# A change to a kernel

A Trainium2 kernel in Tile. Each change is traced through the code before it is run; then its result is given, and at the end why.

## The inputs

From the reference program:

~~~python
D_MODEL = 2048
BATCH = 1
SEQ = 256
DEPTH = 1
CHUNK = 64
N_MEM = 256
HG_WIDTH = D_MODEL // 2
HG_KDIM = 128
HG_HEADS = HG_WIDTH // HG_KDIM
HG_VDIM = HG_WIDTH // HG_HEADS
LRU_WIDTH = D_MODEL // 2
LRU_BLOCKS = 8
LRU_BLOCK = LRU_WIDTH // LRU_BLOCKS
CONV_WIDTH = 4
LRU_C = 8.0
XA_HEADS = 4
XA_HEAD_DIM = D_MODEL // XA_HEADS
D_FF = 256 * ((8 * D_MODEL // 3 + 255) // 256)
N_BRANCH = 2
IN_COLS = 4 * HG_WIDTH + 2 * LRU_WIDTH + N_BRANCH * D_MODEL
EPS = 1e-6
kernel_name = 'hybrid_hgrn2_rglru_gated_merge_macaron'
~~~

The reference program's inputs, by name, type and shape:

~~~text
x: float32 [1, 256, 2048]
mem: float32 [1, 256, 2048]
ffn1_norm: float32 [1, 2048]
ffn1_w_up: float32 [1, 2048, 11264]
ffn1_w_down: float32 [1, 5632, 2048]
mix_norm: float32 [1, 2048]
w_in: float32 [1, 2048, 10240]
b_gate: float32 [1, 2, 2048]
hgrn_lb_logits: float32 [2, 1024]
hgrn_norm: float32 [1, 1024]
conv_w: float32 [1, 4, 1024]
conv_b: float32 [1, 1024]
lru_wa: float32 [1, 8, 128, 128]
lru_ba: float32 [1, 1024]
lru_wx: float32 [1, 8, 128, 128]
lru_bx: float32 [1, 1024]
lru_lambda: float32 [1, 1024]
w_branch_a: float32 [1, 1024, 2048]
w_branch_b: float32 [1, 1024, 2048]
w_out: float32 [1, 2048, 2048]
xattn_norm: float32 [1, 2048]
mem_norm: float32 [1, 2048]
xattn_wq: float32 [1, 2048, 2048]
xattn_wkv: float32 [1, 2048, 4096]
xattn_wo: float32 [1, 2048, 2048]
ffn2_norm: float32 [1, 2048]
ffn2_w_up: float32 [1, 2048, 11264]
ffn2_w_down: float32 [1, 5632, 2048]
final_norm: float32 [2048]
~~~

## The kernel

This version passes the check below.

~~~python
from contextlib import ExitStack, contextmanager
from itertools import count
import concourse.bass as bass
import concourse.tile as tile
from concourse import mybir
from concourse._compat import with_exitstack
F32 = mybir.dt.float32
F32R = mybir.dt.float32r
ACT = mybir.ActivationFunctionType
ALU = mybir.AluOpType
P = 128
T = 256
D = 2048
KT = D // P
DFF = 5632
FT = DFF // P
NG = DFF // 512
EPS = 1e-6
HEADS = 4
HD = D // HEADS
LEVELS = [1, 2, 4, 8, 16, 32, 64]
BACC = {"dynamic_dma_scratch_size": 1024}
VEC = {}
_at = 0
for _name, _n in [
    ("ffn1_norm", 16), ("mix_norm", 16), ("xattn_norm", 16), ("mem_norm", 16),
    ("ffn2_norm", 16), ("hgrn_norm", 8), ("lb0", 8), ("lb1", 8), ("lam", 8), ("conv_w", 32),
    ("conv_b", 8), ("ba", 8), ("bx", 8),
    ("ident", P), ("masks", 64 * 5),
]:
    VEC[_name] = (_at, _n)
    _at += _n
NVEC = _at
PAD = 16
def ffn_order():
    out, down = [("plain", 0, p) for p in range(8)], [("down", 0, 1, c, 0) for c in range(4)]
    for g in range(1, NG):
        out += [(("mixed", "fast")[p % 2], g, p) for p in (0, 1, 2, 3, 5, 4, 7, 6)]
        if g > 2 and g % 2:
            down = [("down", g - 2, 2, c, b) for c in range(4) for b in (g - 2, g - 1)]
        n = 2 if g < 3 else 4
        out, down = out + down[:n], down[n:]
    return out + [("down", NG - 2, 2, c, b) for c in range(4) for b in (NG - 2, NG - 1)]
@with_exitstack
def block_kernel(ctx: ExitStack, tc: tile.TileContext, xT, xin, memT, vec, gfin, bgate, lruw, wu1, wd1, win, wv,
                 wg, wab, wout, wq, wk, wvm, wo, wu2, wd2, out_):
    nc = tc.nc
    pe, dve, act, sp = nc.tensor, nc.vector, nc.scalar, nc.sync
    def pool(name, bufs, **kw):
        return ctx.enter_context(tc.tile_pool(name=name, bufs=bufs, **kw))
    const = pool("const", 1)
    rawp = pool("raw", 3)
    hp = pool("h", 3)
    lp = pool("l", 3)
    slots = pool("slots", 24)
    small = pool("small", 2)
    psum = pool("psum", 8, space=bass.MemoryType.PSUM)
    scoped = {}
    @contextmanager
    def scope(**pools):
        with ExitStack() as inner:
            for name, bufs in pools.items():
                scoped[name] = inner.enter_context(tc.tile_pool(name=name, bufs=bufs, reuse_waits="tile"))
            yield
            scoped.clear()
    def slot(dt=F32, name="slot"):
        return slots.tile([P, 1024], dt, name=name, tag="slot")
    def t1(name="t1"):
        return scoped["tmp"].tile([P, T], F32, name=name, tag="t1")
    def bank(name="acc"):
        return psum.tile([P, 512], F32, name=name, tag="acc")
    vt = const.tile([P, NVEC], F32, name="vt")
    small_n = VEC["ident"][0]
    act.dma_start(vt[:, :small_n], vec[:, :small_n])
    def col(name, i=0, n=1):
        a = VEC[name][0] + i
        return vt[:, a:a + n]
    ones = const.tile([P, P], F32, name="ones")
    dve.memset(ones, 1.0)
    warm = bank("warm")
    for _ in range(12):
        pe.matmul(warm[:, :P], ones, ones, start=True, stop=True)
    eps = const.tile([P, 1], F32, name="eps")
    act.activation(eps, ones[:, :1], ACT.Copy, scale=EPS)
    xt = [const.tile([P, 4 * T], F32, name=f"x{q}") for q in range(4)]
    x = [xt[k // 4][:, (k % 4) * T:(k % 4 + 1) * T] for k in range(KT)]
    ident = col("ident", 0, P)
    def split(h, l, raw):
        act.activation(h, raw, ACT.Copy)
        dve.tensor_tensor(out=l, in0=raw, in1=h.bitcast(F32), op=ALU.subtract)
    def split_tiles():
        return hp.tile([P, 2048], F32R, name="h", tag="h"), lp.tile([P, 2048], F32R, name="l", tag="l")
    plan, ahead = [], []
    orders = dict.fromkeys(("ffn1", "ffn2"), ffn_order())
    def plan_ffn(name, wu, wd):
        for e in orders[name]:
            src = wd[e[4], e[3]] if e[0] == "down" else wu[e[1], e[2]]
            plan.append(((name,) + e, src, e[0] == "fast"))
    def plan_columns(name, w, which):
        plan.extend(((name, i), w[i], False) for i in which)
    def plan_rows(name, w, g):
        plan.extend(((name, g, kq), w[g, kq], False) for kq in range(w.shape[1]))
    plan_ffn("ffn1", wu1, wd1)
    for hf in range(2):
        for base in (8, 0):
            plan_columns("in", win, range(base + hf * 4, base + hf * 4 + 4))
        plan_rows("v", wv, hf)
        plan_columns("in", win, range(16 + hf * 4, 20 + hf * 4))
    for hf in range(2):
        for base in (24, 32):
            plan_columns("in", win, range(base + hf * 4, base + hf * 4 + 4))
    for name, w, n in (("gate", wg, 8), ("ab", wab, 8), ("out", wout, 4)):
        for g in range(n):
            plan_rows(name, w, g)
    plan_columns("q", wq, range(KT))
    plan_columns("k", wk, range(KT))
    for name, w in (("mv", wvm), ("o", wo)):
        for g in range(4):
            plan_rows(name, w, g)
    plan_ffn("ffn2", wu2, wd2)
    head, rest = [], {}
    planned = count()
    in_turn = ExitStack()
    def weights(*key):
        while plan and len(ahead) < 2:
            i = next(planned)
            k, src, fast = plan.pop(0)
            if i == 0:
                in_turn.enter_context(tc.manual_schedule(engines={sp.engine, act.engine, dve.engine}))
            if i < len(head):
                head[i]()
            ahead.append((k, prepare(src, fast, 4 if i < 4 else 1)))
            if i in rest:
                rest[i]()
            if i == 7:
                in_turn.close()
        k, w = ahead.pop(0)
        assert k == key, (k, key)
        return w
    def prepare(src, fast, cuts=1):
        raw = rawp.tile([P, 2048], F32, name="raw", tag="raw")
        n = 2048 // cuts
        if not fast:
            h, l = split_tiles()
            for a in range(0, 2048, n):
                sp.dma_start(raw[:, a:a + n], src[:, a:a + n])
                split(h[:, a:a + n], l[:, a:a + n], raw[:, a:a + n])
            return h, l
        sp.dma_start(raw, src)
        td = scoped["td"].tile([P, 2048], F32, name="td", tag="td")
        two = [v[:, a:a + 1024].rearrange("p (i n) -> p i n", i=2) for v, a in ((td, 0), (raw, 512))]
        dve.tensor_tensor(out=two[0], in0=raw[:, None, :512].broadcast_to([P, 2, 512]), in1=two[1], op=ALU.subtract)
        dve.tensor_tensor(out=td[:, 1024:1536], in0=raw[:, 1024:1536], in1=td[:, :512], op=ALU.subtract)
        dve.tensor_tensor(out=td[:, 1536:], in0=raw[:, 1536:], in1=td[:, 1024:1536], op=ALU.subtract)
        h, l = split_tiles()
        split(h[:, 512:], l[:, 512:], raw[:, 512:])
        th = hp.tile([P, 2048], F32R, name="h", tag="h")
        tl = scoped["tl"].tile([P, 2048], F32R, name="tl", tag="tl")
        for a in (0, 1024):
            split(th[:, a:a + 1024], tl[:, a:a + 1024], td[:, a:a + 1024])
        return (h, l), (th, tl)
    done = {}
    def product(xs, w, late=()):
        acc = bank()
        h, l = w
        def high(ks):
            for k in ks:
                pe.matmul(acc, h[:, k * P:(k + 1) * P], xs[k], start=k == 0, stop=False)
        def low(ks):
            for k in ks:
                done["product"] = pe.matmul(acc[:, :T], l[:, k * P:(k + 1) * P], xs[k][:, :T], start=False,
                                            stop=k == KT - 1).ins
        high(range(KT - 4))
        was_late = bool(late)
        if was_late:
            flush(late)
            low(range(KT - 4))
        high(range(KT - 4, KT))
        low(range(KT - 4 if was_late else 0, KT))
        return acc
    def rows_product(accs, xs, w, k0, first, last):
        terms = [(xs[k0 + j], t, j) for j in range(4) for t in range(2)]
        h, l = ([v[:, j * 512:(j + 1) * 512] for j in range(4)] for v in w)
        for x, t, j in terms:
            pe.matmul(accs[t], x[:, t * P:][:, :P], h[j], start=first and j == 0, stop=False)
            pe.matmul(accs[t], x[:, T + t * P:][:, :P], h[j], start=False, stop=False)
        for x, t, j in terms:
            done["product"] = pe.matmul(accs[t], x[:, t * P:][:, :P], l[j], start=False, stop=last and j == 3).ins
    def flush(late):
        while late:
            late.pop(0)()
    def summed(acc, out=None, by=None):
        lo = t1("lo")
        act.activation(lo, acc[:, T:], ACT.Copy)
        out = t1("sum") if out is None else out
        dve.tensor_tensor(out=out, in0=acc[:, :T], in1=lo, op=ALU.add)
        if by is not None:
            dve.tensor_tensor(out=out, in0=out, in1=by, op=ALU.mult)
        return out
    class Operands:
        def __init__(self):
            self.tiles = []
            self.cur = None
        def new(self):
            if len(self.tiles) % 2 == 0:
                self.cur = slot(F32R, "ops")
            t = self.cur[:, (len(self.tiles) % 2) * 512:][:, :512]
            self.tiles.append(t)
            return t
        def add(self, src, gain=None):
            t = self.new()
            if gain is None:
                act.activation(t[:, :T], src, ACT.Copy)
                dve.tensor_tensor(out=t[:, T:], in0=src, in1=t[:, :T].bitcast(F32), op=ALU.subtract)
            else:
                act.activation(t[:, :T], src, ACT.Copy, scale=gain)
                dve.scalar_tensor_tensor(out=t[:, T:], in0=src, scalar=gain, in1=t[:, :T].bitcast(F32),
                                         op0=ALU.mult, op1=ALU.subtract)
            return t
        def add_two(self, acc):
            a = self.new()
            self.new()
            ov = self.cur.rearrange("p (z s c) -> p z s c", z=2, s=2)
            av = acc.rearrange("p (z c) -> p z c", z=2)
            act.activation(ov[:, :, 0], av, ACT.Copy)
            dve.tensor_tensor(out=ov[:, :, 1], in0=av, in1=ov[:, :, 0].bitcast(F32), op=ALU.subtract)
    class Squares:
        def __init__(self):
            self.ss = None
        def add(self, src):
            if self.ss is None:
                self.ss = small.tile([P, T], F32, name="ss", tag="ss")
                act.activation(self.ss, src, ACT.Square)
            else:
                s = t1("sq")
                act.activation(s, src, ACT.Square)
                dve.tensor_tensor(out=self.ss, in0=self.ss, in1=s, op=ALU.add)
        def rstd(self):
            acc = bank()
            pe.matmul(acc[:, :T], ones, self.ss, start=True, stop=True)
            std = t1("std")
            act.activation(std, acc[:, :T], ACT.Sqrt, bias=eps, scale=1.0 / D)
            r = small.tile([P, T], F32, name="rstd", tag="rstd", bufs=3)
            dve.reciprocal(out=r, in_=std)
            return r
        def rstd_tokens(self):
            acc = bank()
            for t in range(2):
                pe.matmul(acc[:, t:t + 1], self.ss[:, t * P:(t + 1) * P], ones[:, :1], start=True, stop=True)
            std = small.tile([P, 2], F32, name="stdt", tag="stdt")
            act.activation(std, acc[:, :2], ACT.Sqrt, bias=eps, scale=1.0 / D)
            r = small.tile([P, 2], F32, name="rtok", tag="rtok")
            dve.reciprocal(out=r, in_=std)
            return r
    FFN_POOLS = dict(td=1, tl=1, ev=1, hd=1)
    class TokenSquares:
        def __init__(self):
            self.ss = small.tile([P, 8 + PAD], F32, name="sst", tag="sst")[:, :8]
        def add(self, c, ts=range(2)):
            for t in ts:
                name = "hd" if "hd" in scoped else "tmp2"
                junk = scoped[name].tile([P, 512], F32, name="junk", tag=name)
                act.activation(junk, xt[c][:, t * 512:(t + 1) * 512], ACT.Square,
                               accum_out=self.ss[:, t * 4 + c:t * 4 + c + 1])
        def rstd_tokens(self, ts=range(2)):
            std = small.tile([P, 2], F32, name="stdt", tag="stdt")
            r = small.tile([P, 2], F32, name="rtok", tag="rtok")
            a, n = ts[0], len(ts)
            s, q = std[:, a:a + n], r[:, a:a + n]
            dve.tensor_reduce(out=s, in_=self.ss[:, 4 * a:4 * (a + n)].rearrange("p (t c) -> p t c", t=n),
                              axis=mybir.AxisListType.X, op=ALU.add)
            act.activation(s, s, ACT.Sqrt, bias=eps, scale=1.0 / D)
            dve.reciprocal(out=q, in_=s)
            return r
    def by_feature(r):
        diag = t1("diag")
        for t in range(2):
            dve.tensor_scalar(out=diag[:, t * P:(t + 1) * P], in0=ident, scalar1=r[:, t:t + 1], scalar2=None,
                              op0=ALU.mult)
        acc = bank()
        pe.matmul(acc[:, :T], ones, diag, start=True, stop=True)
        o = small.tile([P, T], F32, name="rstd", tag="rstd", bufs=3)
        act.activation(o, acc[:, :T], ACT.Copy)
        return o
    def turned(tile, n=2):
        accs = [bank(), bank()]
        for m in range(4):
            for t in range(2):
                pe.transpose(accs[m // 2][:, m % 2 * T + t * P:][:, :P], tile[:, t * 512 + m * P:][:, :P], ident)
        return accs
    def normed(ops, c, gain):
        accs = turned(xt[c])
        for m in range(4):
            ops.add(accs[m // 2][:, m % 2 * T:][:, :T], col(gain, 4 * c + m))
    def operand_pairs(src, gain, q, xg, out):
        for a in src:
            i = len(out)
            g = xg[:, i * 512:(i + 1) * 512]
            for z in range(2):
                act.activation(g[:, z * T:][:, :T], a[:, z * T:(z + 1) * T], ACT.Copy,
                               scale=col(gain, 4 * q + 2 * i + z))
            h, l = slot(F32R, "xh"), slot(F32R, "xl")
            split(h[:, :512], l[:, :512], g)
            out.append((h, l))
        def sums():
            s = slot(name="xs")
            for i, (h, l) in enumerate(out):
                a = [xg[:, i * 512 + j * P:][:, :P] for j in range(4)]
                o = [s[:, i * 512 + j * P:][:, :P] for j in range(4)]
                n = 512 if i else 256
                for to, x, y, op in (((o[0], a[1], a[3], ALU.add), (o[1], o[0], a[0], ALU.subtract),
                                      (o[2], a[1], a[0], ALU.subtract), (o[3], a[2], o[1], ALU.subtract)) if i else
                                     ((o[0], a[0], a[1], ALU.subtract), (o[1], a[2], a[3], ALU.subtract))):
                    dve.tensor_tensor(out=to, in0=x, in1=y, op=op)
                split(h[:, 512:512 + n], l[:, 512:512 + n], s[:, i * 512:i * 512 + n])
        return sums
    def three(products):
        for acc, (ah, al), (bh, bl), start, _ in products:
            pe.matmul(acc, ah, bh, start=start, stop=False)
            pe.matmul(acc, al, bh, start=False, stop=False)
        for acc, (ah, al), (bh, bl), _, stop in products:
            pe.matmul(acc, ah, bl, start=False, stop=stop)
    def part(pair, i, n):
        return [v[:, i * n:(i + 1) * n] for v in pair]
    PRODUCTS = {
        "fast": [(0, 1, 0), (2, 3, 1), (7, 2, 2), (4, 4, 3), (6, 5, 4), (5, 6, 5), (3, 7, 6)],
        "mixed": [(0, 1, 1), (2, 3, 1), (1, 1, 6), (3, 3, 6), (1, 0, 3), (3, 2, 3), (4, 0, 2), (5, 2, 2)],
        "plain": [(0, 1, 0), (2, 3, 0), (1, 1, 3), (3, 3, 3), (0, 0, 1), (2, 2, 1), (1, 0, 2), (3, 2, 2)],
    }
    def ffn(name, pairs, sq, then, begin=(), sums=()):
        order = orders[name]
        uses = {}
        for e in order:
            if e[0] != "down":
                for i, (_, _, n) in enumerate(PRODUCTS[e[0]]):
                    uses.setdefault((e[1], n), []).append((e[2], i))
        hids, accs = {}, {}
        late = []
        rstd = None
        def activate(sg, gate, up, t):
            act.activation(sg, gate, ACT.Silu, scale=rstd[:, t:t + 1])
            dve.scalar_tensor_tensor(out=sg, in0=up, scalar=rstd[:, t:t + 1], in1=sg, op0=ALU.mult, op1=ALU.mult)
        def turn(g, hid):
            for y in range(2):
                acc = bank()
                for z in range(2):
                    for t in range(2):
                        pe.transpose(acc[:, z * T + t * P:][:, :P], hid[t][:, (2 * y + z) * P:][:, :P], ident)
                o = slot(F32R, "hidop")
                ov = o.rearrange("p (z s c) -> p z s c", z=2, s=2)
                av = acc.rearrange("p (z c) -> p z c", z=2)
                act.activation(ov[:, :, 0], av, ACT.Copy)
                dve.tensor_tensor(out=ov[:, :, 1], in0=av, in1=ov[:, :, 0].bitcast(F32), op=ALU.subtract)
                hids[2 * g + y] = o
        def tick():
            for i in range(len(late)):
                n, f = late.pop(0)
                if n > 1:
                    late.append((n - 1, f))
                else:
                    f()
        for at, e in enumerate(order):
            w = weights(name, *e)
            kind = e[0]
            following = order[at + 1][0] if at + 1 < len(order) else None
            if kind != "down":
                g, p = e[1:]
                fast = kind == "fast"
                products = []
                for i, (a, b, n) in enumerate(PRODUCTS[kind]):
                    u = uses[g, n]
                    if u[0] == (p, i):
                        accs[n] = bank()
                    products.append((accs[n], part(pairs[p], a, P), part(w[b // 4] if fast else w, b % 4, 512),
                                     u[0] == (p, i), u[-1] == (p, i)))
                three(products)
                last = at + 1 == len(order) or order[at + 1][1] != g or following == "down"
                if kind == "fast" and p == 7 or last:
                    if p == 7 or kind == "plain":
                        ev = scoped["ev"].tile([P, 2048], F32, name="ev", tag="ev")
                        e0, e1, e2, e3 = (ev[:, i * 512:(i + 1) * 512] for i in range(4))
                        if rstd is None:
                            rstd = sq.rstd_tokens()
                if kind == "fast" and p == 7:
                    act.activation(e0, accs[0], ACT.Copy)
                    dve.tensor_tensor(out=e1, in0=accs[5], in1=e0, op=ALU.add)
                    dve.tensor_tensor(out=e2, in0=accs[4], in1=e1, op=ALU.add)
                elif last:
                    if kind == "plain":
                        activate(e0, accs[0], accs[1], 0)
                        activate(e3, accs[3], accs[2], 1)
                    else:
                        for o, n, x in ((e0, 1, e0), (e1, 3, e1), (e1, 2, e1)):
                            dve.tensor_tensor(out=o, in0=accs[n], in1=x, op=ALU.add)
                        activate(e0, e0, e1, 0)
                        for o, n, x in ((e3, 6, e2), (e2, 3, e2)):
                            dve.tensor_tensor(out=o, in0=accs[n], in1=x, op=ALU.add)
                        activate(e3, e3, e2, 1)
                    late.append((4 if g else 2, lambda g=g, hid=(e0, e3): turn(g, hid)))
            else:
                first, n, c, block = e[1:]
                if block == first:
                    accs["down"] = [bank(), bank()]
                for t in range(2):
                    products = []
                    for k in range(4):
                        a = hids[2 * block + k // 2][:, k % 2 * 512:][:, :512]
                        products.append((accs["down"][t], (a[:, t * P:][:, :P], a[:, T + t * P:][:, :P]),
                                         part(w, k, 512), block == first and k == 0, block == first + n - 1 and k == 3))
                    three(products)
                    if block == first + n - 1:
                        o = xt[c][:, t * 512:(t + 1) * 512]
                        dve.scalar_tensor_tensor(out=o, in0=accs["down"][t], scalar=0.5, in1=o, op0=ALU.mult,
                                                 op1=ALU.add)
                        if block == NG - 1:
                            then(c, t)
            if sums and not begin:
                sums.pop(0)()
            flush(begin)
            tick()
    pairs1, sq1 = [], TokenSquares()
    xq, sums1 = {}, []
    def head_x(p):
        q = p // 2
        if p % 2 == 0:
            xq[q] = slot(name="xf"), slot(name="xg"), []
        src, xg, out = xq[q]
        a = p % 2 * 512
        sp.dma_start(src[:, a:a + 512], xT[:, p * 512:(p + 1) * 512])
        sums = operand_pairs([src[:, a:a + 512]], "ffn1_norm", q, xg, out)
        if p % 2:
            sums1.append(sums)
        pairs1.append(out[-1])
    def head_residual(i):
        for c in (2 * i, 2 * i + 1):
            for t in range(2):
                sp.dma_start(xt[c][:, t * 512:(t + 1) * 512], xin[t * P:(t + 1) * P, c * 512:(c + 1) * 512])
            sq1.add(c)
        if i:
            sp.dma_start(vt[:, small_n:NVEC], vec[:, small_n:])
    head += [lambda p=p: head_x(p) for p in range(8)]
    for i in range(2):
        rest[4 + i] = lambda i=i: head_residual(i)
    for q, i in enumerate((6, 8, 9, 11)):
        rest[i] = lambda q=q: sums1[q]()
    par = const.tile([P, 96], F32, name="par")
    lb, oml, c8, nc8 = (par[:, i * 8:(i + 1) * 8] for i in range(4))
    w = [par[:, 32 + i * 8:40 + i * 8] for i in range(8)]
    def parameters():
        l0, l1, lam = col("lb0", 0, 8), col("lb1", 0, 8), col("lam", 0, 8)
        dve.tensor_tensor(out=w[0], in0=l0, in1=l1, op=ALU.max)
        dve.tensor_tensor(out=w[1], in0=l0, in1=w[0], op=ALU.subtract)
        dve.tensor_tensor(out=w[2], in0=l1, in1=w[0], op=ALU.subtract)
        act.activation(w[1], w[1], ACT.Exp)
        act.activation(w[2], w[2], ACT.Exp)
        dve.tensor_tensor(out=w[2], in0=w[1], in1=w[2], op=ALU.add)
        dve.reciprocal(out=w[2], in_=w[2])
        dve.tensor_tensor(out=lb, in0=w[1], in1=w[2], op=ALU.mult)
        dve.tensor_scalar(out=oml, in0=lb, scalar1=-1.0, scalar2=1.0, op0=ALU.mult, op1=ALU.add)
        act.activation(w[3], lam, ACT.Abs)
        act.activation(w[3], w[3], ACT.Exp, scale=-1.0)
        dve.tensor_scalar(out=w[4], in0=w[3], scalar1=2.0, scalar2=None, op0=ALU.add)
        dve.reciprocal(out=w[4], in_=w[4])
        dve.tensor_tensor(out=w[4], in0=w[3], in1=w[4], op=ALU.mult)
        dve.tensor_tensor(out=w[5], in0=w[4], in1=w[4], op=ALU.mult)
        dve.tensor_scalar(out=w[6], in0=w[5], scalar1=1.0 / 19, scalar2=None, op0=ALU.mult)
        for k in range(8, 0, -1):
            dve.scalar_tensor_tensor(out=w[6], in0=w[6], scalar=1.0 / (2 * k + 1), in1=w[5],
                                     op0=ALU.add, op1=ALU.mult)
        dve.scalar_tensor_tensor(out=w[6], in0=w[6], scalar=1.0, in1=w[4], op0=ALU.add, op1=ALU.mult)
        dve.tensor_scalar(out=w[7], in0=lam, scalar1=0.0, scalar2=None, op0=ALU.min)
        dve.scalar_tensor_tensor(out=w[7], in0=w[6], scalar=-2.0, in1=w[7], op0=ALU.mult, op1=ALU.add)
        dve.tensor_scalar(out=c8, in0=w[7], scalar1=8.0, scalar2=None, op0=ALU.mult)
        dve.tensor_scalar(out=nc8, in0=w[7], scalar1=-8.0, scalar2=None, op0=ALU.mult)
    xs2, sq2 = Operands(), TokenSquares()
    late2 = []
    def to_mix(c, t):
        sq2.add(c, [t])
        if t == 0:
            return
        if c == 0:
            parameters()
        if c < 3:
            normed(xs2, c, "mix_norm")
        else:
            late2.append(lambda: normed(xs2, c, "mix_norm"))
    with scope(**FFN_POOLS):
        ffn("ffn1", pairs1, sq1, to_mix)
    middle = ExitStack()
    middle.enter_context(scope(tmp=8, tmp2=2, scores=1, extra=2))
    xs = xs2.tiles
    side = []
    def pump(n):
        while n > 0 and side:
            try:
                with tc.issue_after(done["product"]):
                    n -= n if next(side[0]) else 1
            except StopIteration:
                side.pop(0)
    def heads(t):
        return t.rearrange("p (h t) -> p h t", h=4)
    Q, F, G, XB, GB = ({} for _ in range(5))
    v = [scoped["extra"].tile([P, 1024], F32, name=f"v{t}", tag="extra") for t in range(2)]
    rs = {}
    def proj(i):
        acc = product(xs, weights("in", i), late2)
        if not rs:
            rs["t"] = sq2.rstd_tokens()
            rs["f"] = by_feature(rs["t"])
        return acc
    def unit_silu(to, base, i):
        hf, h = divmod(i, 4)
        if h == 0:
            to[hf] = slot(name="silu")
        s = summed(proj(base + i), by=rs["f"])
        o = heads(to[hf])[:, h]
        act.activation(o, s, ACT.Sigmoid)
        dve.tensor_tensor(out=o, in0=o, in1=s, op=ALU.mult)
    def unit_f(i):
        hf, h = divmod(i, 4)
        if h == 0:
            F[hf] = slot(name="f")
        s = summed(proj(8 + i), by=rs["f"])
        o = heads(F[hf])[:, h]
        act.activation(s, s, ACT.Sigmoid)
        dve.tensor_scalar(out=o, in0=s, scalar1=oml[:, i:i + 1], scalar2=lb[:, i:i + 1], op0=ALU.mult, op1=ALU.add)
    def unit_plain(to, base, i):
        hf, h = divmod(i, 4)
        if h == 0:
            to[hf] = slot(name="plain")
        summed(proj(base + i), out=heads(to[hf])[:, h], by=rs["f"])
    vacc = {}
    def unit_v(g, kq):
        if kq == 0:
            vacc[g] = [bank(), bank()]
        rows_product(vacc[g], xs, weights("v", g, kq), 4 * kq, kq == 0, kq == 3)
        if kq == 3:
            for t in range(2):
                act.activation(v[t][:, g * 512:(g + 1) * 512], vacc[g][t], ACT.Copy, scale=rs["t"][:, t:t + 1])
    gates = {}
    def unit_gate(g, kq):
        if kq == 0:
            vacc["gate", g] = [bank(), bank()]
            if g % 2 == 0:
                vacc["bias"] = slot(name="bgate")
                sp.dma_start(vacc["bias"], bgate[:, g * 512:(g + 2) * 512])
        accs = vacc["gate", g]
        rows_product(accs, xs, weights("gate", g, kq), 4 * kq, kq == 0, kq == 3)
        if kq == 3:
            o = gates[g] = slot(name="gate")
            for t in range(2):
                dve.scalar_tensor_tensor(out=o[:, t * 512:(t + 1) * 512], in0=accs[t], scalar=rs["t"][:, t:t + 1],
                                         in1=vacc["bias"][:, g % 2 * 512:][:, :512], op0=ALU.mult, op1=ALU.add)
            act.activation(o, o, ACT.Sigmoid)
    Y = {}
    def hgrn(hf):
        q, f = Q[hf], F[hf]
        kk = slot(name="k")
        dve.tensor_scalar(out=kk, in0=f, scalar1=-1.0, scalar2=1.0, op0=ALU.mult, op1=ALU.add)
        yield
        S = scoped["scores"].tile([P, 3 * 512], F32, name="S", tag="S")
        Sv = S.rearrange("p (g h t) -> p g h t", g=3, h=4)
        qv, kv = heads(q), heads(kk)
        for g in range(2):
            acc = bank()
            for h in range(4):
                pe.matmul(acc[:, h * P:(h + 1) * P], kv[:, h, g * P:(g + 1) * P], qv[:, h, g * P:(g + 1) * P],
                          start=True, stop=True)
            dve.tensor_tensor(out=Sv[:, g], in0=acc.rearrange("p (h t) -> p h t", h=4),
                              in1=ident[:, None, :].broadcast_to([P, 4, P]), op=ALU.mult)
            yield
        dve.tensor_tensor(out=q, in0=q, in1=f, op=ALU.mult)
        yield
        tots = slot(name="tots")
        tot, at = f, 0
        for li, n in enumerate(LEVELS):
            acc = bank()
            if n >= 32:
                for g in range(2):
                    for h in range(4):
                        i = g * 4 + h
                        for a in range(0, P, 2 * n):
                            s = g * P + a
                            pe.matmul(acc[a:a + n, i * n:(i + 1) * n], kv[:, h, s:s + n], qv[:, h, s + n:s + 2 * n],
                                      start=True, stop=True)
                for a in range(0, P, 2 * n):
                    act.activation(S[a:a + n, :1024].rearrange("p (i t) -> p i t", t=P)[:, :, a + n:a + 2 * n],
                                   acc[a:a + n, :8 * n].rearrange("p (i n) -> p i n", n=n), ACT.Copy)
                yield
            for g in range(2 if n < 32 else 0):
                for h in range(4):
                    i = g * 4 + h
                    r = qv[:, h, g * P:(g + 1) * P].rearrange("p (j two n) -> p j two n", two=2, n=n)[:, :, 1]
                    pe.matmul(acc[:, i * 64:(i + 1) * 64], kv[:, h, g * P:(g + 1) * P], r, start=True, stop=True)
            if n < 32:
                part = scoped["tmp2"].tile([P, 512], F32, name="part", tag="part")
                dve.tensor_tensor(out=part.rearrange("p (i t) -> p i t", i=8),
                                  in0=acc.rearrange("p (i t) -> p i t", i=8),
                                  in1=col("masks", li * 64, 64)[:, None, :].broadcast_to([P, 8, 64]), op=ALU.mult)
                yield
                to = S[:, :1024].rearrange("p (i two n) -> p i two n", two=2, n=n)[:, :, 1]
                dve.tensor_tensor(out=to, in0=to, in1=part.rearrange("p (i n) -> p i n", n=n), op=ALU.add)
                yield
            pairs = tot.rearrange("p (j two) -> p j two", two=2)
            for t, side_of, by in ((q, 1, 0), (kk, 0, 1)):
                o = t.rearrange("p (j two n) -> p j two n", two=2, n=n)[:, :, side_of]
                dve.tensor_tensor(out=o, in0=o, in1=pairs[:, :, by:by + 1].broadcast_to([P, 512 // n, n]), op=ALU.mult)
                yield
            if n < 64:
                new = tots[:, at:at + 512 // n]
                at += 512 // n
                dve.tensor_tensor(out=new, in0=pairs[:, :, 0], in1=pairs[:, :, 1], op=ALU.mult)
                tot = new
        acc = bank()
        for h in range(4):
            pe.matmul(acc[:, h * P:(h + 1) * P], kv[:, h, :P], qv[:, h, P:], start=True, stop=True)
        act.activation(S[:, 1024:], acc, ACT.Copy)
        yield True
        y = Y["a", hf] = slot(name="ya")
        for pair in range(2):
            os, squares = [], []
            for z in range(2):
                h = pair * 2 + z
                c = (hf * 4 + h) * P
                o = bank()
                pe.matmul(o[:, :T], v[0][:, c:c + P], Sv[:, ::2, h, :], start=True, stop=False)
                pe.matmul(o[:, P:T], v[1][:, c:c + P], Sv[:, 1, h, :], start=False, stop=True)
                os.append(o)
                s = t1("osq")
                act.activation(s, o[:, :T], ACT.Square)
                squares.append(s)
            yield True
            ss = bank()
            for z in range(2):
                pe.matmul(ss[:, z * T:(z + 1) * T], ones, squares[z], start=True, stop=True)
            std = scoped["tmp2"].tile([P, 512], F32, name="ostd", tag="part")
            act.activation(std, ss, ACT.Sqrt, bias=eps, scale=1.0 / P)
            yield
            for z in range(2):
                h = pair * 2 + z
                o = heads(y)[:, h]
                r = std[:, z * T:(z + 1) * T]
                dve.reciprocal(out=r, in_=r)
                dve.tensor_tensor(out=o, in0=os[z][:, :T], in1=r, op=ALU.mult)
                dve.scalar_tensor_tensor(out=o, in0=o, scalar=col("hgrn_norm", hf * 4 + h), in1=heads(G[hf])[:, h],
                                         op0=ALU.mult, op1=ALU.mult)
                yield
    def lru(hf):
        xb = heads(XB[hf])
        xc, r, i, a = slot(name="xc"), slot(name="r"), slot(name="i"), slot(name="a")
        lw = slot(name="lw")
        sp.dma_start(lw, lruw[:, hf * 1024:(hf + 1) * 1024])
        for n in range(4):
            b = hf * 4 + n
            o = heads(xc)[:, n]
            act.activation(o, xb[:, n], ACT.Identity, bias=col("conv_b", b), scale=col("conv_w", b))
            for j in range(1, 4):
                dve.scalar_tensor_tensor(out=o[:, j:], in0=xb[:, n, :T - j], scalar=col("conv_w", j * 8 + b),
                                         in1=o[:, j:], op0=ALU.mult, op1=ALU.add)
            yield
        yield True
        for to, wi, bias in ((r, 0, "ba"), (i, 4, "bx")):
            for n in range(4):
                if n % 2 == 0:
                    acc = bank()
                o = acc[:, n % 2 * T:][:, :T]
                pe.matmul(o, lw[:, (wi + n) * P:(wi + n + 1) * P], heads(xc)[:, n], start=True, stop=True)
                act.activation(heads(to)[:, n], o, ACT.Sigmoid, bias=col(bias, hf * 4 + n))
        for n in range(4):
            b = hf * 4 + n
            act.activation(heads(a)[:, n], heads(r)[:, n], ACT.Exp, scale=c8[:, b:b + 1])
            act.activation(heads(r)[:, n], heads(r)[:, n], ACT.Tanh, scale=nc8[:, b:b + 1])
        m = slot(name="m")
        act.activation(m, a, ACT.Square)
        dve.scalar_tensor_tensor(out=m, in0=m, scalar=1.0, in1=r, op0=ALU.add, op1=ALU.mult)
        yield
        act.activation(m, m, ACT.Sqrt)
        dve.memset(heads(m)[:, :, 0:1], 1.0)
        dve.memset(heads(a)[:, :, 0:1], 0.0)
        dve.tensor_tensor(out=xc, in0=xc, in1=i, op=ALU.mult)
        yield
        dve.tensor_tensor(out=xc, in0=xc, in1=m, op=ALU.mult)
        yield
        dve.tensor_tensor_scan(out=r, data0=a, data1=xc, initial=0.0, op0=ALU.mult, op1=ALU.add)
        yield
        yield
        y = Y["b", hf] = slot(name="yb")
        act.activation(GB[hf], GB[hf], ACT.Gelu_apprx_tanh)
        dve.tensor_tensor(out=y, in0=r, in1=GB[hf], op=ALU.mult)
        yield
    units = []
    for hf in range(2):
        units += [lambda i=i: unit_f(i) for i in range(hf * 4, hf * 4 + 4)]
        units += [lambda i=i: unit_silu(Q, 0, i) for i in range(hf * 4, hf * 4 + 4)]
        units += [lambda hf=hf, kq=kq: unit_v(hf, kq) for kq in range(4)]
        units += [lambda i=i: unit_silu(G, 16, i) for i in range(hf * 4, hf * 4 + 4)]
        units += [lambda hf=hf: side.append(hgrn(hf))]
    for hf in range(2):
        units += [lambda i=i: unit_plain(XB, 24, i) for i in range(hf * 4, hf * 4 + 4)]
        units += [lambda i=i: unit_plain(GB, 32, i) for i in range(hf * 4, hf * 4 + 4)]
        units += [lambda hf=hf: side.append(lru(hf))]
    for g in range(8):
        units += [lambda g=g, kq=kq: unit_gate(g, kq) for kq in range(4)]
    for u in units:
        u()
        pump(2)
    pump(1 << 30)
    ys = Operands()
    for which in "ab":
        for h in range(8):
            ys.add(heads(Y[which, h // 4])[:, h % 4])
    merged = Operands()
    late = []
    def merge(c, accs):
        m = slot(name="merge")
        for t in range(2):
            o = m[:, t * 512:(t + 1) * 512]
            g = [gates[2 * c + b][:, t * 512:(t + 1) * 512] for b in range(2)]
            dve.tensor_tensor(out=o, in0=accs[0][t], in1=g[0], op=ALU.mult)
            dve.tensor_tensor(out=g[1], in0=accs[1][t], in1=g[1], op=ALU.mult)
            dve.tensor_tensor(out=o, in0=o, in1=g[1], op=ALU.add)
        def turn():
            for acc in turned(m):
                merged.add_two(acc)
        late.append(turn)
    accs = []
    for g in range(8):
        accs.append([bank(), bank()])
        for kq in range(2):
            rows_product(accs[-1], ys.tiles[8 * (g % 2):], weights("ab", g, kq), 4 * kq, kq == 0, kq == 1)
            flush(late)
        if g % 2:
            merge(g // 2, accs)
            accs = []
    def to_residual(c, accs):
        for t in range(2):
            o = xt[c][:, t * 512:(t + 1) * 512]
            dve.tensor_tensor(out=o, in0=accs[t], in1=o, op=ALU.add)
    xs3, sq3 = Operands(), TokenSquares()
    for c in range(4):
        accs = [bank(), bank()]
        for kq in range(4):
            rows_product(accs, merged.tiles, weights("out", c, kq), 4 * kq, kq == 0, kq == 3)
            flush(late)
        to_residual(c, accs)
        sq3.add(c)
        late.append(lambda c=c: normed(xs3, c, "xattn_norm"))
    qs = Operands()
    ms, sqm = Operands(), Squares()
    for m in range(KT):
        acc = product(xs3.tiles, weights("q", m), late)
        if m == 0:
            rstd = by_feature(sq3.rstd_tokens())
            dve.tensor_scalar(out=rstd, in0=rstd, scalar1=HD ** -0.5, scalar2=None, op0=ALU.mult)
        qs.add(summed(acc, by=rstd))
        if m % 4 == 0:
            mt = slot(name="mem")
            sp.dma_start(mt, memT[:, m * T:(m + 4) * T])
        mk = heads(mt)[:, m % 4]
        ms.add(mk, col("mem_norm", m))
        sqm.add(mk)
    ks = Operands()
    for m in range(KT):
        acc = product(ms.tiles, weights("k", m))
        if m == 0:
            rmem, rmtok = sqm.rstd(), sqm.rstd_tokens()
        ks.add(summed(acc, by=rmem))
    probs = {}
    def scores(h):
        p = slot(name="p")
        pv = p.rearrange("p (t m) -> p t m", t=4)
        for t in range(2):
            acc = bank()
            for j in range(4):
                d = h * 4 + j
                a, b = t * P, T + t * P
                pe.matmul(acc, qs.tiles[d][:, a:a + P], ks.tiles[d], start=(j == 0), stop=False)
                pe.matmul(acc[:, :T], qs.tiles[d][:, b:b + P], ks.tiles[d][:, :T], start=False, stop=(j == 3))
            s = summed(acc, out=pv[:, t])
            st = small.tile([P, 4], F32, name="st", tag="st", bufs=4)
            dve.tensor_reduce(out=st[:, 0:1], in_=s, axis=mybir.AxisListType.X, op=ALU.max)
            dve.tensor_scalar(out=st[:, 1:2], in0=st[:, 0:1], scalar1=-1.0, scalar2=None, op0=ALU.mult)
            act.activation(s, s, ACT.Exp, bias=st[:, 1:2], accum_out=st[:, 2:3])
            dve.reciprocal(out=st[:, 3:4], in_=st[:, 2:3])
            dve.tensor_scalar(out=s, in0=s, scalar1=st[:, 3:4], scalar2=None, op0=ALU.mult)
            yield
        acc = bank()
        for mt in range(2):
            for t in range(2):
                pe.transpose(acc[:, mt * T + t * P:][:, :P], pv[:, t, mt * P:(mt + 1) * P], ident)
        ps = slot(F32R, "ps")
        psv = ps.rearrange("p (m t) -> p m t", m=2)
        av = acc.rearrange("p (m t) -> p m t", m=2)
        act.activation(psv[:, :, :T], av, ACT.Copy)
        dve.tensor_tensor(out=psv[:, :, T:], in0=av, in1=psv[:, :, :T].bitcast(F32), op=ALU.subtract)
        probs[h] = ps
        yield
    side += [scores(h) for h in range(HEADS)]
    vs = {}
    for g in range(4):
        accs = [bank(), bank()]
        for kq in range(4):
            rows_product(accs, ms.tiles, weights("mv", g, kq), 4 * kq, kq == 0, kq == 3)
            pump(1)
        for t in range(2):
            s = slot(F32R, "vs")
            f = scoped["tmp2"].tile([P, 512], F32, name="vf", tag="part")
            act.activation(f, accs[t], ACT.Copy, scale=rmtok[:, t:t + 1])
            act.activation(s[:, :512], f, ACT.Copy)
            dve.tensor_tensor(out=s[:, 512:], in0=f, in1=s[:, :512].bitcast(F32), op=ALU.subtract)
            vs[g, t] = s
    pump(1 << 30)
    os = Operands()
    for h in range(HEADS):
        for j in range(4):
            acc = bank()
            for t in range(2):
                ps = probs[h][:, t * 512:(t + 1) * 512]
                s = vs[h, t]
                pe.matmul(acc, s[:, j * P:(j + 1) * P], ps, start=(t == 0), stop=False)
                pe.matmul(acc[:, :T], s[:, 512 + j * P:512 + (j + 1) * P], ps[:, :T], start=False, stop=(t == 1))
            os.add(summed(acc))
    pairs2, sums2, sq4 = [], [], TokenSquares()
    def to_ffn(c):
        out = []
        sums2.append(operand_pairs(turned(xt[c]), "ffn2_norm", c, slot(name="xg"), out))
        pairs2.extend(out)
        if c < 2:
            sums2.pop(0)()
    for c in range(4):
        accs = [bank(), bank()]
        for kq in range(4):
            rows_product(accs, os.tiles, weights("o", c, kq), 4 * kq, kq == 0, kq == 3)
            flush(late)
        to_residual(c, accs)
        sq4.add(c)
        late.append(lambda c=c: to_ffn(c))
    middle.close()
    sq5 = TokenSquares()
    gains = []
    def to_out(c, t):
        if c % 2 == t == 0:
            gains.append(slot(name="gfin"))
            sp.dma_start(gains[-1], gfin[:, c * 512:c * 512 + 1024])
        g = gains[c // 2][:, c % 2 * 512:][:, :512]
        sq5.add(c, [t])
        y = [xt[i][:, t * 512:(t + 1) * 512] for i in range(4)]
        if c < 3:
            dve.tensor_tensor(out=y[c], in0=y[c], in1=g, op=ALU.mult)
        if c == 2 and t:
            root = small.tile([P, 1], F32, name="root", tag="root")
            act.activation(root, y[c][:, :1], ACT.Abs)
            act.activation(root, root, ACT.Sqrt)
        if c == 3:
            r = sq5.rstd_tokens([t])[:, t:t + 1]
            dve.scalar_tensor_tensor(out=y[3], in0=y[3], scalar=r, in1=g, op0=ALU.mult, op1=ALU.mult)
            act.activation(y[0], y[0], ACT.Copy, scale=r)
            dve.tensor_scalar(out=y[2], in0=y[2], scalar1=r, scalar2=None, op0=ALU.mult)
            act.activation(y[1], y[1], ACT.Copy, scale=r)
            for i, q in ((3, sp), (0, act), (2, sp), (1, act)):
                q.dma_start(out_[t * P:(t + 1) * P, i * 512:(i + 1) * 512], y[i])
    with scope(**FFN_POOLS):
        ffn("ffn2", pairs2, sq4, to_out, late, sums2)
def _layout(inputs):
    import numpy as np
    a = {k: np.asarray(v) for k, v in inputs.items()}
    def columns(w):
        k, m = w.shape
        return np.ascontiguousarray(w.reshape(k // P, P, m // P, P).transpose(2, 1, 0, 3)).reshape(m // P, P, k)
    def rows(w):
        m = w.shape[1]
        w = w.reshape(-1, 4, P, m // 512, 512).transpose(3, 0, 2, 1, 4)
        return np.ascontiguousarray(w).reshape(m // 512, -1, P, 2048)
    def up(w):
        w = w.reshape(8, 2, P, 2, NG, 512)[:, :, :, ::-1]
        return np.ascontiguousarray(w.transpose(4, 0, 2, 1, 3, 5)).reshape(NG, 8, P, 2048)
    def down(w):
        w = w.reshape(NG, 4, P, 4, 512)
        return np.ascontiguousarray(w.transpose(0, 3, 2, 1, 4)).reshape(NG, 4, P, 2048)
    def by_turns(u, v):
        return np.ascontiguousarray(np.stack([t.reshape(-1, 4, 512) for t in (u, v)], axis=2)).reshape(-1, 2 * D)
    def features(t):
        return np.ascontiguousarray(t[0].T.reshape(KT, P, T).transpose(1, 0, 2)).reshape(P, KT * T)
    def vector(t):
        return t.reshape(-1, P).T
    vec = np.zeros((P, NVEC), np.float32)
    def put(name, t):
        at, n = VEC[name]
        vec[:, at:at + n] = t
    for name in ("ffn1_norm", "mix_norm", "xattn_norm", "mem_norm", "ffn2_norm", "hgrn_norm", "conv_w", "conv_b"):
        put(name, vector(a[name][0]))
    put("lb0", vector(a["hgrn_lb_logits"][0]))
    put("lb1", vector(a["hgrn_lb_logits"][1]))
    put("ba", vector(a["lru_ba"][0]))
    put("bx", vector(a["lru_bx"][0]))
    put("lam", vector(a["lru_lambda"][0]))
    put("ident", np.eye(P, dtype=np.float32))
    s, t = np.arange(P)[:, None], np.arange(64)[None, :]
    put("masks", np.concatenate([(s // n == 2 * (t // n)) for n in LEVELS[:5]], axis=1).astype(np.float32))
    w = a["w_in"][0]
    win = columns(np.concatenate([w[:, :2048], w[:, 3072:6144]], axis=1))
    wg = rows(by_turns(w[:, 6144:8192], w[:, 8192:]))
    bgate = by_turns(*(np.broadcast_to(b, (P, D)) for b in a["b_gate"][0]))
    lruw = np.stack([a["lru_wa"][0].reshape(2, 4, P, P), a["lru_wx"][0].reshape(2, 4, P, P)], axis=1)
    lruw = lruw.transpose(3, 0, 1, 2, 4)
    wab = rows(by_turns(a["w_branch_a"][0], a["w_branch_b"][0]))
    wkv = a["xattn_wkv"][0]
    return {
        "xT": features(a["x"]), "xin": np.ascontiguousarray(a["x"][0]), "memT": features(a["mem"]), "vec": vec,
        "gfin": np.ascontiguousarray(np.broadcast_to(a["final_norm"], (P, D))),
        "bgate": bgate,
        "lruw": np.ascontiguousarray(lruw).reshape(P, 16 * P),
        "wu1": up(a["ffn1_w_up"][0]), "wd1": down(a["ffn1_w_down"][0]),
        "win": win, "wv": rows(w[:, 2048:3072]), "wg": wg, "wab": wab, "wout": rows(a["w_out"][0]),
        "wq": columns(a["xattn_wq"][0]), "wk": columns(wkv[:, :D]), "wvm": rows(wkv[:, D:]),
        "wo": rows(a["xattn_wo"][0]),
        "wu2": up(a["ffn2_w_up"][0]), "wd2": down(a["ffn2_w_down"][0]),
    }
def kernel(**inputs):
    import numpy as np
    import concourse.bacc as bacc
    from concourse.bass_utils import run_bass_kernel_spmd
    arrays = _layout(inputs)
    nc = bacc.Bacc("TRN2", target_bir_lowering=False, num_devices=1, **BACC)
    args = [
        nc.dram_tensor(n, t.shape, mybir.dt.from_np(t.dtype), kind="ExternalInput").ap() for n, t in arrays.items()
    ]
    args.append(nc.dram_tensor("out", (T, D), F32, kind="ExternalOutput").ap())
    with tile.TileContext(nc) as tc:
        block_kernel(tc, *args)
    r = run_bass_kernel_spmd(nc, [arrays], core_ids=[0])
    return unlayout(np.asarray(r.results[0]["out"]))
def unlayout(o):
    return o.reshape(1, T, D)
~~~

## The check

Each version is built for the chip and then run in the instruction-level simulator with its race detector on. The run must end, and the outputs must be finite and agree with the reference within bounds. A version can fail by a data race, a semaphore race, a deadlock, NaN or inf, wrong values, a read of memory that it has not written, or a refusal by the build. The simulator fills memory that was never written with NaN and refuses most reads of bytes that still belong to an earlier tile. Tile gives a tile its slot at its first write; tiles of one tag take their slots in the order in which the code first writes them, while other ready work may be reordered; a deadlock over slots is found when the kernel is built.

## Change 1, to the kernel above

~~~diff
--- before.py
+++ after.py
@@ -441,7 +441,7 @@
     head += [lambda p=p: head_x(p) for p in range(8)]
     for i in range(2):
         rest[4 + i] = lambda i=i: head_residual(i)
-    for q, i in enumerate((6, 8, 9, 11)):
+    for q, i in enumerate((3, 6, 7, 8)):
         rest[i] = lambda q=q: sums1[q]()
     par = const.tile([P, 96], F32, name="par")
     lb, oml, c8, nc8 = (par[:, i * 8:(i + 1) * 8] for i in range(4))
~~~

### Trace

1. The diff has one hunk. The tuple enumerated for `rest[i] = lambda q=q: sums1[q]()` goes from (6, 8, 9, 11) to (3, 6, 7, 8). The deferred sums of x quarters 0 to 3 now run at preparations 3, 6, 7 and 8. The buffers touched are the `slot` tag ("xs", columns 512 and up of "xh"/"xl", and reads of "xg"). No shape, PSUM bank or pool size changes.

2. Does a new key overwrite another entry? `rest[4 + i]` for i in 0..1 sets keys 4 and 5 to `head_residual`. The new keys 3, 6, 7, 8 are disjoint from those, so all six entries survive. `q=q` binds each value.

3. Does `sums1[q]` exist when called? In `weights`, `head[i]()` runs first, then `prepare`, then `rest[i]()`. `head_x(p)` appends only `if p % 2`, so the list has length 1 after i=1, 2 after i=3, 3 after i=5 and 4 after i=7.
 - i=3 needs index 0: length 2.
 - i=6 needs index 1: length 3.
 - i=7 needs index 2: length 4.
 - i=8 needs index 3: length 4.
 No IndexError follows. The margin is never negative.

4. Is each closure's data complete? The appended closure comes from the odd p call of its quarter. It shares `out` and `xg`, and both pairs are in `out` by then: quarter 0 from p=0,1, quarter 1 from p=2,3, quarter 2 from p=4,5, quarter 3 from p=6,7. For element 0, n=256 and `o[0]`, `o[1]` fill 256 columns of `s`. For element 1, four blocks fill columns 512 to 1023 of `s`. The `xg` columns read were written by the two scaled copies. `operand_pairs` reads "ffn1_norm" from the small part of `vt`, loaded at the start; the sums read no `vt`, so they do not need the late load of "ident" at i=5. No unwritten bytes are read.

5. Are the sums traced before their first consumer? Entries 0 to 7 are plain and use operand parts 0 to 3, columns 0 to 511. Entry 8 is mixed with p=0 and uses parts 4 and 5. Calling `weights` for entry e has prepared through e+1, so at entry 8 preparation 9 is done and all four sums are already traced. Previously the last sum came at i=11, so every sum now comes earlier than it did. The low halves read by plain matmuls are not rewritten by `h[:, 512:512 + n]`.

6. Can the slots run out under ordered issue? Live counts in code order:
 - i=0: xf, xg, xh, xl = 4. i=1: 6, then xf0 ends, 5.
 - i=2: 9. i=3: 11, then 10; xs0 makes 11, and after the sums xs0 and xg0 end, leaving 9.
 - i=4: 13. i=5: 15, then 14. i=6: 18; xs1 makes 19, then 17.
 - i=7: 19, then 18; xs2 makes 19, then 17. i=8: xs3 makes 18, then 16.
 The peak of 19 is under 24. The last figure is the 16 operand tiles that stay for the FFN; the "xg" tiles end earlier than before, so the first "hidop" tiles meet no greater demand.

7. Three sums now fall within `tc.manual_schedule(engines={sp.engine, act.engine, dve.engine})`, since `in_turn.close()` follows `rest[7]`; before, only the sum at 6 did. Could ordered ACT and DVE work wait on something behind it? The sum at 3 follows `prepare` 3, whose h tile (3 buffers) waits for entry 0's matmuls. Those matmuls are traced, and need pair 0 and weights 0, both earlier in order. At i=7, h needs entry 4's release; products through entry 5 are traced and need only earlier pairs and splits. Plain group 0 uses four accumulators, first evacuated after entry 7, and one warm bank, so 5 of 8 banks are held. Each dependency points backward, and no cycle appears.

8. Neighbours and legality: each sum alternates DVE tensor_tensor on SBUF and `split` (ACT copy, then DVE subtract). All operands start at partition 0, so the Trainium skill's different-quadrant hang condition is not met. ACT reads `s` after DVE writes it, and PE reads h and l later; these cross-engine edges run through Tile tiles and get its semaphores. `rest[4]` and `rest[5]` squares use `hd` and `sst`, which the sums do not touch.

9. Arithmetic is unchanged: the same operands, operations and rounding, only earlier. The riskiest access is `sums1[2]` at i=7, inside the ordered region with 19 slots live. It is closed by `sums1.append(sums)` at p=5 and by 24 slots. The forecast is a pass.

Verdict before the run: it passes the check (chance of passing: 95 in 100).

### Result

The version passed the check. It also gave the right result on a Trainium2 chip.

## Why change 1 passed

A near version read memory that it had not written, or went out of bounds:

~~~text
RuntimeError: Attempt to read data for sbuf tensor sst_99 (id: 13) accessed memory that's partially uninitialized
~~~

From that version to this one:

~~~diff
--- before.py
+++ after.py
@@ -442,5 +442,5 @@
     for i in range(2):
         rest[4 + i] = lambda i=i: head_residual(i)
-    for q, i in enumerate((4, 6, 7, 8)):
+    for q, i in enumerate((3, 6, 7, 8)):
         rest[i] = lambda q=q: sums1[q]()
     par = const.tile([P, 96], F32, name="par")
~~~

The change assigns into the dict that already holds the residual loads, and its easiest failure is a key collision. `rest[4 + i] = lambda i=i: head_residual(i)` stores keys 4 and 5. The line `for q, i in enumerate((3, 6, 7, 8)):` then adds keys that miss both, so all six entries run.

The near version used 4 in place of 3. Its `rest[i] = lambda q=q: sums1[q]()` replaced `head_residual(0)`, the only source of `sq1.add(c)` for c = 0 and 1. Columns 0, 1, 4 and 5 of the sum tile then had no writer, while `rstd_tokens` reduces all eight. The message fits: `sst_99` is "partially uninitialized". The same loss would leave `xt[0]` and `xt[1]` unloaded.

The deciding rule comes from the code (a later dict assignment wins), and the message shows its effect. The other bound is list length: `sums1.append(sums)` runs at odd p before `rest[i]()`, so index 0 at i=3 finds two entries and index 2 at i=7 finds four. The first mixed entry, which needs the sums, calls `weights` after preparation 8 has been traced. The 24 slots cover a peak of 19.

The trace in hindsight. The forecast was right. Step 2 decided it: it found keys 4 and 5 taken by `head_residual` and the new keys disjoint, exactly the fault of the near version. Recounted: list lengths 2, 3, 4, 4 at i=3, 6, 7, 8; slot peak 19 of 24, ending at 16; three sums inside the ordered region against one before; at most five of eight banks held (four accumulators, and the warm bank, which has no access after its twelfth matmul). The pass settles the doubt of step 7, a cycle in the ordered region, for the build, and the chip run gave the right result. No step rested on left-out lines.

To carry over. When a change renumbers the keys of a table of deferred actions, list every key assigned to that table and check that none replaces an action whose writes are still needed; then check that each action's data is in place at its new turn.
